# A change to a kernel

A Trainium2 kernel in raw Bass for eight cores. Each change is traced through the code before it is run; then its result is given, and at the end why.

## The inputs

From the reference program:

~~~python
D_MODEL = 1024
BATCH = 16
SEQ = 2048
DEPTH = 1
DEC_BATCH = 16
DEC_SEQ = 64
PAST_LEN = 4096
CHUNK = 64
N_MEM = 256
H_A = 8
DH_A = 64
BAND_CHUNKS = 8
WIN_A = BAND_CHUNKS * CHUNK
REL_CLIP = 128
H_B = 4
DH_B = 64
H_M = 4
DH_M = 128
D_A = H_A * DH_A
D_B = H_B * 2 * DH_B
D_M = H_M * DH_M
N_BRANCH = 3
D_IN = 3 * D_A + 3 * D_B + D_M + N_BRANCH * D_MODEL
D_FF = 2816
CONV_W = 3
Q_BLOCK = 128
EPS = 1e-6
NEG_INF = -1e30
def setup_inputs(seed: int = 0) -> dict:
    key = jax.random.key(seed)
    ks = iter(jax.random.split(key, 40))
    def nrm(shape, scale=1.0):
        return jax.random.normal(next(ks), shape, jnp.float32) * scale
    a_buf = min(WIN_A, PAST_LEN)
    return {
        "x_prompt": nrm((BATCH, SEQ, D_MODEL)),
        "x_sample": nrm((DEC_BATCH, DEC_SEQ, D_MODEL)),
        "mem_prompt": nrm((BATCH, N_MEM, D_MODEL)),
        "cache_a_k": nrm((DEPTH, DEC_BATCH, a_buf, H_A, DH_A)),
        "cache_a_v": nrm((DEPTH, DEC_BATCH, a_buf, H_A, DH_A)),
        "cache_b_k": nrm((DEPTH, DEC_BATCH, PAST_LEN, H_B, 2 * DH_B)),
        "cache_b_v": nrm((DEPTH, DEC_BATCH, PAST_LEN, H_B, 2 * DH_B)),
        "cache_mem_k": nrm((DEPTH, DEC_BATCH, N_MEM, H_M, DH_M)),
        "cache_mem_v": nrm((DEPTH, DEC_BATCH, N_MEM, H_M, DH_M)),
        "state_ffn_conv": nrm((DEPTH, DEC_BATCH, CONV_W - 1, D_FF)),
        "g_mix": 1.0 + nrm((DEPTH, D_MODEL), 0.02),
        "w_in": nrm((DEPTH, D_MODEL, D_IN), D_MODEL ** -0.5),
        "b_gate": nrm((DEPTH, N_BRANCH * D_MODEL), 0.02),
        "rel_bias": nrm((DEPTH, H_A, 2 * REL_CLIP + 1), 0.1),
        "lam_q": nrm((DEPTH, 2, DH_B), 0.1),
        "lam_k": nrm((DEPTH, 2, DH_B), 0.1),
        "g_sub": 1.0 + nrm((DEPTH, 2 * DH_B), 0.02),
        "g_mem": 1.0 + nrm((DEPTH, D_MODEL), 0.02),
        "w_mem_kv": nrm((DEPTH, D_MODEL, 2 * D_M), D_MODEL ** -0.5),
        "w_oa": nrm((DEPTH, D_A, D_MODEL), D_A ** -0.5),
        "w_ob": nrm((DEPTH, D_B, D_MODEL), D_B ** -0.5),
        "w_om": nrm((DEPTH, D_M, D_MODEL), D_M ** -0.5),
        "w_out": nrm((DEPTH, D_MODEL, D_MODEL), D_MODEL ** -0.5),
        "g_ffn": 1.0 + nrm((DEPTH, D_MODEL), 0.02),
        "w_up": nrm((DEPTH, D_MODEL, 2 * D_FF), D_MODEL ** -0.5),
        "w_conv": nrm((DEPTH, CONV_W, D_FF), CONV_W ** -0.5),
        "b_conv": nrm((DEPTH, D_FF), 0.02),
        "w_down": nrm((DEPTH, D_FF, D_MODEL), D_FF ** -0.5),
        "g_final": 1.0 + nrm((D_MODEL,), 0.02),
    }
~~~

## The kernel

This version passes the check below. Parts that the changes do not touch are left out, as marked.

~~~python
import numpy as np
from contextlib import ExitStack
import concourse.bass as bass
import concourse.mybir as mybir
from concourse.bass_utils import run_bass_kernel_spmd
F32 = mybir.dt.float32
BF16 = mybir.dt.bfloat16
AF = mybir.ActivationFunctionType
ALU = mybir.AluOpType
AX = mybir.AxisListType
D = 1024
KD = 8
SEQ = 2048
TS = 512
NSTEP = SEQ // TS
DFF = 2816
NFF = 22
LPAST = 4096
EPS = 1e-6
# ... lines 20 to 25 stand in the diff
        self.handle = handle
        self.count = 0
class Values:
# ... lines 29 to 39 left out
    def up(self, name, *events):
        s = self.sema(name)
        s.count += 1
        for ev in events:
            self.events[ev] = (name, s.count)
        return s.handle, 1
    def up_dma(self, name, *events):
        s = self.sema(name)
        s.count += 16
        for ev in events:
            self.events[ev] = (name, s.count)
        return s.handle, 16
# ... lines 52 to 54 left out
        return self.known is not None and event in self.known.events
# ... lines 56 to 68 left out
    def wait_ge(self, *event):
        if self.values.known is None:
            return
        name, value = self.values.known.events[event]
        if self.passed.get(name, 0) < value:
            self.passed[name] = value
            self.e.wait_ge(self.values.sema(name).handle, value)
def build_nc():
    known = None
    for _ in range(2):
# ... lines 79 to 84 left out
def program(nc, es, v):
    pe, act, dve, pool, sp = [Engine(e, v) for e in (nc.tensor, nc.scalar, nc.vector, nc.gpsimd, nc.sync)]
    def din(name, shape):
        return nc.dram_tensor(name, list(shape), F32, kind="ExternalInput").ap()
    def dout(name, shape):
        return nc.dram_tensor(name, list(shape), F32, kind="ExternalOutput").ap()
    def sb(name, shape, dt):
        return es.enter_context(nc.sbuf_tensor("s_" + name, list(shape), dt))
    xp = din("xp", [2, SEQ, D]); xs = din("xs", [2, 64, D]); memp = din("memp", [2, 256, D])
    cak = din("cak", [2, 512, 512]); cav = din("cav", [2, 512, 512])
# ... lines 95 to 103 stand in the diff
    relT_d = din("relT", [128, 8, 640]); rbfar_d = din("rbfar", [128, 8])
    ident_d = din("ident", [128, 128]); kmq_d = din("kmq", [128, 128])
    posB_d = din("posB", [128, 16]); posS_d = din("posS", [128, 33])
# ... lines 107 to 116 left out
    strip = sb("strip", [128, 8, 640], BF16)
# ... lines 118 to 123 left out
    gb = sb("gb", [128, 3, D], F32)
    kbT = sb("kbT", [128, 4, SEQ], BF16); vb = sb("vb", [128, 16, 4, 130], BF16)
# ... lines 126 to 129 left out
    U = sb("U", [128, NFF, TS], BF16)
    omT = sb("omT", [128, 4, TS], BF16)
    oaT, obT = U[:, 12:16, :], U[:, 16:20, :]
    ring = sb("ring", [128, NRING, RING_COLS], BF16)
# ... lines 134 to 136 left out
    wk = sb("wk", [128, 6, 512], F32)
    abuf = sb("abuf", [128, 3, 514], F32)
# ... lines 139 to 150 left out
    qmT = lambda h: U[:, 8 + h, :]
    SAMPLE = 8
    prompt = lambda n: n < SAMPLE
# ... lines 154 to 163 stand in the diff
            norms += [("mix", n + 1, i) for i in range(len(tiles(n + 1)))]
        norms += [("fin", n, i) for i in range(len(tiles(n)))]
        loads += [(n, ("in", g)) for _, g in PROJ] + [(n, ("mg", f)) for f in range(8)]
        loads += [(n, ("out", g)) for g in range(2)] + [(n, ("up", c)) for c in range(NFF // 2)]
# ... lines 168 to 202 stand in the diff
            pe.wait_ge("free", g - 7)
        return ps[g % 7]
# ... lines 205 to 215 left out
        kind, n, i = key[0], key[1], key[2]
# ... lines 217 to 222 left out
        return staged(key) and key[0] in ("tva", "tvb", "tmv")
# ... lines 224 to 240 left out
    def s_ahead(n, i):
        k = ahead_no[(n, i)]
        if k >= 3:
            pn, pi = ahead[k - 3]
            sp.wait_ge("xn", norm_no[("mix", pn, pi)])
        for f in (6, 7):
            sp.wait_ge("m", n - 1, f)
        if k % 3:
            sp.wait_ge("ffn", n - 1, NFF - 1)
        c0, tsz = tiles(n)[i]
        src = xp[n // 4, (n % 4) * TS + c0:(n % 4) * TS + c0 + tsz, :] if prompt(n) else xs[i, :, :]
        sp.e.dma_start(out=x_rows("mix", n, i)[0:tsz, :], in_=src).then_inc(*v.up_dma("ahead%d" % (k % 3), ("xin", "mix", n, i)))
# ... lines 253 to 255 left out
        if kind in ("mix", "mem"):
# ... lines 257 to 269 left out
    def a_hT(kind, n, i, c0, tsz):
        u = norm_no[(kind, n, i)]
        if by_act(i):
            act.wait_ge("tr", u)
            act.e.activation(out=hT[:, :, c0:c0 + tsz], in_=psT.rearrange("p (k c) -> p k c", k=KD)[:, :, 0:tsz],
                             func=AF.Copy).then_inc(*v.up("a_hT", ("hT", u), ("bank7", v.of("bank7", ("norm", u)))))
    def d_xn(kind, n, i, tsz):
        u = norm_no[(kind, n, i)]
        dve.wait_ge("rstd", u)
        dve.wait_ge("gain", kind, 0)
# ... lines 280 to 282 left out
        dve.e.scalar_tensor_tensor(out=xn[0:tsz, u % 2, :], in0=x_rows(kind, n, i)[0:tsz, :], scalar=stat[0:tsz, u % 32:u % 32 + 1],
                                   in1=gb[0:tsz, g, :], op0=ALU.mult, op1=ALU.mult).then_inc(*v.up("d_xn", ("xn", u)))
# ... lines 285 to 291 left out
        for i in range(4 if kind == "mem" else len(tiles(n))):
            pe.wait_ge("hT", norm_no[(kind, n, i)])
    def a_stage(key, bk, tsz, ncol, dst):
# ... lines 295 to 304 left out
        act.e.dma_start(out=dst, in_=stg[0:tsz, s % 3, 0:ncol]).then_inc(*v.up_dma("stored%d" % (s % 3), ("stored", s)))
# ... lines 306 to 315 left out
    def p_copy(key, dst, tsz):
        s = v.of("stg", key)
        pool.wait_ge("stg", s)
        pool.e.tensor_copy(out=dst, in_=stg[0:tsz, s % 3, :].rearrange("p (h d) -> p h d", h=dst.shape[1])).then_inc(*v.up("p_vcopy", ("vcopy", s), ("vrow", key)))
    def t_fm(key, wv, c0, K, rhs, ncols, kpart=128):
# ... lines 321 to 324 left out
    def t_tm(key, lhs, tsz, wv, ncol, K, waits=None):
        bk = begin(key)
        for k in range(K):
            if waits is not None:
                pe.wait_ge(*waits(k))
# ... lines 330 to 336 stand in the diff
        for i in range(4):
            t_norm("mem", 0, i, 128)
        t_wait_hT("mem", 0)
# ... lines 340 to 349 left out
        for i in range(4):
            v.number("stg", ("tmv", 0, i))
            t_tm(("tmv", 0, i), lambda k: hT[:, k, i * 128:(i + 1) * 128], 128, wv, 512, KD)
        t_slot_done(("mem", 0), ("mem", 1))
    def a_mem():
# ... lines 355 to 383 stand in the diff
            p_load_x(0, i)
        for i in range(4):
            p_copy(("tmv", 0, i), mv[:, i, :, 0:128], 128)
    def p_load_x(n, i):
        c0, tsz = tiles(n)[i]
        src = xp[n // 4, (n % 4) * TS + c0:(n % 4) * TS + c0 + tsz, :] if prompt(n) else xs[i, :, :]
        if n == 0:
            pool.wait_ge("xn", norm_no[("mem", 0, i)])
        else:
            pool.wait_ge("stored_y", n - 1, i)
        pool.e.dma_start(out=xt[0:tsz, i, :], in_=src).then_inc(*v.up_dma("xin%d" % i, ("xres", n, i), *([("xin", "mix", 0, i)] if n == 0 else [])))
# ... lines 395 to 404 left out
        if kind in ("tka", "tva"):
# ... lines 406 to 409 left out
        for kind, g in PROJ:
# ... lines 411 to 414 left out
    def t_proj(n):
        t_wait_hT("mix", n)
        for kind, g, fm, tm in proj_parts(n):
# ... lines 418 to 422 left out
            if tm:
                for i, (c0, tsz) in enumerate(tiles(n)):
                    key = ("t" + kind, n, i)
                    if staged(key):
                        v.number("stg", key)
                    t_tm(key, lambda k: hT[:, k, c0:c0 + tsz], tsz, wv, 512, KD)
# ... lines 429 to 434 stand in the diff
                    act.e.activation(out=fm_dst(kind, n, c), in_=bank((kind, n, c))[:, 0:ntok(n)], func=AF.Copy
                                     ).then_inc(*v.up("a_ev", ("ev", (kind, n, c)), freed((kind, n, c))))
            if tm:
                for i, (c0, tsz) in enumerate(tiles(n)):
# ... lines 439 to 441 left out
                    elif by_act(i):
                        act.wait_ge("full", key)
                        act.e.activation(out=va[:, (4 * n + i) % 8, :, 0:64], in_=bank(key).rearrange("p (h d) -> p h d", h=8), func=AF.Copy
# ... lines 445 to 450 stand in the diff
                    dve.e.tensor_copy(out=fm_dst(kind, n, c), in_=bank((kind, n, c))[:, 0:ntok(n)]
                                      ).then_inc(*v.up("d_ev", ("ev", (kind, n, c)), freed((kind, n, c))))
            if tm:
                for i, (c0, tsz) in enumerate(tiles(n)):
# ... lines 455 to 457 left out
                    elif not by_act(i):
                        dve.wait_ge("full", key)
# ... lines 460 to 466 stand in the diff
                if not pool_copies(key):
                    continue
                if prompt(n):
                    dst = va[:, (4 * n + i) % 8, :, 0:64] if kind == "va" else vb[:, (4 * n + i) % 16, :, 0:128]
                else:
                    dst = va[0:64, i, :, 0:64] if kind == "va" else vb[0:64, i, :, 0:128]
# ... lines 473 to 505 left out
    def t_qk(n, its, i):
        kind, h, kt, j, q0, q1, u, first, last = its[i]
# ... lines 508 to 510 left out
        if kind == "M":
            pe.wait_ge("ev", ("qm", n, h))
            for x in range(2):
                m = pe.e.matmul(ps[s + x][:, 0:TS], lhsT=mkT[:, h, (2 * (n // 4) + x) * 128:(2 * (n // 4) + x + 1) * 128], rhs=U[:, 8 + h, :], start=True, stop=True)
        else:
            if first:
                pe.wait_ge("ev", ("qa" if kind == "A" else "qb", n, h))
# ... lines 518 to 523 left out
        kind, h, kt, j, q0, q1, u, first, last = its[i]
# ... lines 525 to 540 left out
    def t_turn(n, u):
# ... lines 542 to 545 left out
            m = pe.e.transpose(out=psT[:, i * 128:(i + 1) * 128], in_=onorm[:, u % 2, i, :], identity=ident[:, :])
# ... lines 547 to 552 stand in the diff
                pe.wait_ge("ev", (kind, n, c))
        for kind in ("tva", "tvb"):
# ... lines 555 to 569 left out
    def a_exp(n, its, i):
        kind, h, kt, j, q0, q1, u, first, last = its[i]
# ... lines 572 to 585 left out
        c0, bias = (max(q0, 256), biasB0[:, 1, o:o + 1]) if h == 0 else (q0, biasB[:, h, o:o + 1])
        act.e.activation(out=p(c0, TS), in_=sc(c0, TS), func=AF.Exp, bias=bias, scale=0.125
                         ).then_inc(*v.up("a_exp", ("exp", n, i), *own))
    def a_attn(n):
        its = items(n)
        for i in range(len(its) + 5):
            if i < len(its):
                a_exp(n, its, i)
            for u in at(its, i, 4):
                if UNITS[u][0] == "B":
                    r = ssb[:, u % 2, :]
                    act.wait_ge("ssq_b", n, u)
                    act.e.activation(out=r, in_=r, func=AF.Ln, bias=EPS, scale=1.0 / 128.0).then_inc(*v.up("a_sq", ("lnsq_b", n, u)))
                    act.wait_ge("lnsq_b", n, u)
                    act.e.activation(out=r, in_=r, func=AF.Exp, scale=-0.5).then_inc(*v.up("a_sq", ("rsub", n, u)))
    def d_mask(n, its, i):
        kind, h, kt, j, q0, q1, u, first, last = its[i]
# ... lines 603 to 613 left out
    def d_norm(n, u):
        kind, h = UNITS[u]
        slot = u % 2
# ... lines 617 to 661 left out
    def d_attn(n):
# ... lines 663 to 665 left out
        for i in range(len(its) + 7):
# ... lines 667 to 676 left out
            for u in at(its, i, EMPTY):
                dve.wait_ge("turn", n, u)
                dst = oaT[:, u, :] if u < 4 else omT[:, u - 4, :] if u < 8 else obT[:, u - 8, :]
# ... lines 680 to 682 left out
        for i, (kind, h, kt, j, q0, q1, u, first, last) in enumerate(its):
# ... lines 684 to 695 left out
    def with_finish(its):
        ends = {i: it for i, it in enumerate(its) if it[8]}
        for i, it in enumerate(its):
            done = [ends[i - 2]] if i - 2 in ends else []
# ... lines 700 to 703 left out
        kind, h, m, mt, q0, q1, u, first, last = its[i]
# ... lines 705 to 709 left out
        kind, h, m, mt, q0, q1, u, first, last = its[i]
# ... lines 711 to 775 left out
        bb, kind, j = x
# ... lines 777 to 785 left out
    def a_kT(x):
        if by_act(k_no[x]):
            k_ready(act, x)
            dst, src = k_dst(x)
            act.e.activation(out=dst, in_=src, func=AF.Copy
                             ).then_inc(*v.up("a_kT", ("kT", k_no[x]), ("bank7", v.of("bank7", ("k", x)))))
    def d_kT(x):
        if not by_act(k_no[x]):
            k_ready(dve, x)
            dst, src = k_dst(x)
            dve.e.tensor_copy(out=dst, in_=src).then_inc(*v.up("d_kT", ("kT", k_no[x]), ("bank7", v.of("bank7", ("k", x)))))
    def p_kin(x):
        bb, kind, j = x
        q = k_no[x]
        src = {"A": cak, "B": cbk, "M": cmk}[kind][bb, j * 128:(j + 1) * 128, :]
# ... lines 801 to 811 left out
        src = {"A": cav, "B": cbv}[kind][bb, j * 128:(j + 1) * 128, :]
# ... lines 813 to 1004 left out
        for i, it, done in with_finish(its):
# ... lines 1006 to 1012 left out
        for i, it, done in with_finish(its):
# ... lines 1014 to 1021 left out
    def t_merge(n):
# ... lines 1023 to 1042 left out
        for cg in range(2):
            t_slot(n, ("out", cg))
        for i, (c0, tsz) in enumerate(tiles(n)):
            for cg in range(2):
                t_tm(("out", n, i, cg), lambda k: U[:, k, c0:c0 + tsz], tsz, so[cg], 512, KD, waits=lambda k: ("m", n, k))
            if i >= 2:
                t_norm("ffn", n, i - 2, tsz)
        for cg in range(2):
            t_slot_done(n, ("out", cg))
# ... lines 1052 to 1057 stand in the diff
                if f >= 2:
                    act.wait_ge("m", n, f - 2)
                elif prompt(n):
# ... lines 1061 to 1063 left out
                act.e.activation(out=wk[:, (f % 2) * 3 + bb, 0:c], in_=bank(key)[:, 0:c], func=AF.Sigmoid,
                                 bias=bg[:, bb * 8 + f:bb * 8 + f + 1]).then_inc(*v.up("a_gate", ("gate", n, f, bb), freed(key)))
# ... lines 1066 to 1077 stand in the diff
                r = xt[0:tsz, i, cg * 512:(cg + 1) * 512]
                dve.wait_ge("xres", n, i)
                dve.wait_ge("full", key)
                dve.e.tensor_tensor(out=r, in0=bank(key)[0:tsz, 0:512], in1=r, op=ALU.add
                                    ).then_inc(*v.up("d_res", ("res1", n, i, cg), freed(key)))
            if i:
                d_xn("ffn", n, i - 1, tsz)
        if prompt(n):
            d_hT("ffn", n, 1, *tiles(n)[1])
        last = len(tiles(n)) - 1
        d_xn("ffn", n, last, tsz)
# ... lines 1089 to 1095 stand in the diff
            pool.e.tensor_tensor(out=g[0], in0=g[0], in1=g[1], op=ALU.add).then_inc(*v.up("p_m", ("m01", n, f)))
            pool.wait_ge("gmul", n, f, 2)
            pool.wait_ge("m01", n, f)
            pool.e.tensor_tensor(out=U[:, f, 0:c], in0=g[0], in1=g[2], op=ALU.add).then_inc(*v.up("p_m", ("m", n, f)))
# ... lines 1100 to 1102 left out
        for kind, cc in keys:
# ... lines 1104 to 1115 left out
    def t_ffn(n):
# ... lines 1117 to 1133 left out
        if last_t(n) or not prompt(n):
            for _, _, hb in segs(n):
# ... lines 1136 to 1138 left out
                pe.wait_ge("hist", n, NFF - 1, hb)
# ... lines 1140 to 1143 left out
        for cg in range(2):
            for part, (k0, k1) in enumerate(DN_K):
# ... lines 1146 to 1156 left out
                if part < 2:
                    m.then_inc(*v.up("pe_gemm", ("dn_part", n, cg, part)))
                t_slot_done(n, ("dn", cg, part))
                i = 3 * cg + part - 1
# ... lines 1161 to 1172 stand in the diff
                act.wait_ge("conv", n, c - 3)
                act.wait_ge("hist", n, c - 3, segs(n)[-1][2])
            elif n:
                act.wait_ge("conv", n - 1, NFF - 3 + (c - (NFF % 3)) % 3)
                act.wait_ge("hist", n - 1, NFF - 1, segs(n - 1)[-1][2])
# ... lines 1178 to 1184 left out
        if last_t(n) or not prompt(n):
            for _, _, hb in segs(n):
# ... lines 1187 to 1195 left out
                dst = (pconv[n // 4] if prompt(n) else sconv[hb]).rearrange("j (c p) -> c j p", p=128)
                act.e.dma_start(out=dst, in_=stg[0:NFF, s % 3, 0:256].rearrange("c (j p) -> c j p", j=2)
# ... lines 1198 to 1210 stand in the diff
            if c < 3:
# ... lines 1212 to 1229 left out
        def res2(cg):
            for i, (c0, tsz) in enumerate(tiles(n)):
                key = ("dn", n, cg, i)
                r = xt[0:tsz, i, cg * 512:(cg + 1) * 512]
                dve.wait_ge("full", key)
# ... lines 1235 to 1254 stand in the diff
                pool.wait_ge("conv", n, c - 3)
            elif n:
                pool.wait_ge("conv", n - 1, NFF - 3 + (c - (NFF % 3)) % 3)
# ... lines 1258 to 1265 left out
            for q0, m, hb in segs(n):
                a0 = q0 + 2 * hb
                pool.e.tensor_copy(out=ahist[:, hb, c, :], in_=abuf[:, s, a0 + m:a0 + m + 2]).then_inc(*v.up("p_hist", ("hist", n, c, hb)))
    def a_fin(n):
        for i, (c0, tsz) in enumerate(tiles(n)):
            a_stats("fin", n, i, tsz)
            act.wait_ge("yfin", n, i)
            dst = y_p[n // 4, (n % 4) * TS + c0:(n % 4) * TS + c0 + tsz, :] if prompt(n) else y_s[i, :, :]
            act.e.dma_start(out=dst, in_=xt[0:tsz, i, :]).then_inc(*v.up_dma("stored_y%d" % i, ("stored_y", n, i)))
    def d_fin(n):
        for i, (c0, tsz) in enumerate(tiles(n)):
            u = norm_no[("fin", n, i)]
            dve.wait_ge("rstd", u)
            dve.wait_ge("gain", "fin", 0)
            dve.e.scalar_tensor_tensor(out=xt[0:tsz, i, :], in0=xt[0:tsz, i, :], scalar=stat[0:tsz, u % 32:u % 32 + 1],
                                       in1=gb[0:tsz, 2, :], op0=ALU.mult, op1=ALU.mult).then_inc(*v.up("d_fin", ("yfin", n, i)))
    def p_fin(n):
# ... lines 1283 to 1319 stand in the diff
        dve.e.memset(ones[:], 1.0)
        dve.e.memset(onesf[:], 1.0)
        dve.wait_ge("const")
        dve.e.tensor_scalar(out=gsubs[:], in0=gsubs[:], scalar1=1.0 - LAM_INIT, scalar2=None, op0=ALU.mult)
        dve.e.tensor_scalar(out=gsubr[:], in0=gsubr[:], scalar1=1.0 - LAM_INIT, scalar2=None, op0=ALU.mult)
        dve.e.tensor_scalar(out=nrb[:], in0=rbfar[:], scalar1=-1.0, scalar2=None, op0=ALU.mult).then_inc(*v.up("d_set", ("nrb",)))
        dve.e.tensor_tensor(out=wk[:, 0, 0:128], in0=wk[:, 0, 0:128], in1=wk[:, 0, 128:256], op=ALU.mult).then_inc(*v.up("d_set", ("qk_lam",)))
        dve.wait_ge("qk_lam")
        dve.e.tensor_reduce(out=lams[:, 0:1], in_=wk[:, 0, 0:64], axis=AX.X, op=ALU.add)
        dve.e.tensor_reduce(out=lams[:, 1:2], in_=wk[:, 0, 64:128], axis=AX.X, op=ALU.add).then_inc(*v.up("d_set", ("lams",)))
        for h in range(4):
            dve.e.tensor_scalar(out=biasB[:, h, :], in0=wk[:, 1, 0:16], scalar1=SLOPES[h], scalar2=None, op0=ALU.mult)
            dve.e.tensor_scalar(out=biasS[:, h, :], in0=wk[:, 1, 16:49], scalar1=SLOPES[h], scalar2=None, op0=ALU.mult)
        for i in range(2):
            dve.e.tensor_scalar(out=biasB0[:, i, :], in0=wk[:, 1, 0:16], scalar1=SLOPES[0],
                                scalar2=SLOPES[0] * (128.0 if i == 0 else -128.0), op0=ALU.mult, op1=ALU.add)
        dve.e.tensor_scalar(out=wk[:, 0, 256:384], in0=wk[:, 0, 256:384], scalar1=0.0, scalar2=None, op0=ALU.max
                            ).then_inc(*v.up("d_set", ("kmq",)))
        dve.wait_ge("mc")
        for h in range(4):
            dve.e.memset(mcorr[64:128, h, 0:64], 0.0)
        dve.wait_ge("strip", 7)
        dve.e.memset(strip[64:128, :, 0:64], 0.0)
        dve.e.memset(strip[0:64, :, 576:640], 0.0)
        dve.wait_ge("elam")
        dve.e.tensor_tensor(out=nlam[:], in0=lams[:, 1:2], in1=lams[:, 0:1], op=ALU.subtract).then_inc(*v.up("d_set", ("nlam0",)))
        dve.wait_ge("nlam0")
        dve.e.tensor_scalar(out=nlam[:], in0=nlam[:], scalar1=-LAM_INIT, scalar2=None, op0=ALU.add).then_inc(*v.up("d_set", ("setup_d",)))
        dve.wait_ge("setup_d")
    def a_setup():
        act.wait_ge("lams")
        act.e.activation(out=lams[:], in_=lams[:], func=AF.Exp).then_inc(*v.up("a_set", ("elam",)))
        act.wait_ge("kmq")
        for h in range(4):
            x = act.e.activation(out=mcorr[:, h, :], in_=wk[:, 0, 256:384], func=AF.Exp, scale=-2.0 * SLOPES[h])
# ... lines 1355 to 1369 stand in the diff
                for i in range(4):
                    t_norm("mix", n, i, 128)
# ... lines 1372 to 1378 left out
                    t_sM(bb)
# ... lines 1380 to 1389 stand in the diff
            a_proj(n)
            if prompt(n):
# ... lines 1392 to 1397 left out
            a_merge(n)
# ... lines 1399 to 1408 stand in the diff
            d_proj(n)
            if prompt(n):
# ... lines 1411 to 1419 left out
    def gpsimd_program():
        p_setup()
        for n in range(9):
            if prompt(n) and n % 4 == 0:
                if n:
                    pool.wait_ge("full", ("cs", 3, 0))
                    pool.e.memset(ahist[:, 0, :, :], 0.0).then_inc(*v.up("p_set", ("hist0",)))
# ... lines 1427 to 1435 left out
            p_ffn(n)
            p_fin(n)
# ... lines 1438 to 1448 stand in the diff
                    s_ahead(n + 1, 0)
                if key == ("dn", 0, 2):
# ... lines 1451 to 1454 left out
            if (n, key) == (8, ("in", 5)):
                for i in range(2):
                    sp.e.dma_start(out=sa_k[i, 0:448, :], in_=cak[i, 64:512, :]).then_inc(*v.up_dma("stored_c", ("stored_c",)))
                    sp.e.dma_start(out=sa_v[i, 0:448, :], in_=cav[i, 64:512, :]).then_inc(*v.up_dma("stored_c", ("stored_c",)))
            if (n, key) == (8, ("in", 1)):
                sp.wait_ge("full", ("cs", 7, 0))
                sp.e.dma_start(out=ahist[:, :, :, :], in_=sconvT[:, :, :, :]).then_inc(*v.up_dma("hist_in", ("hist_in",)))
        for s in range(3):
            sp.wait_ge("stored", max(x for x in range(v.count("stg")) if x % 3 == s))
        for i in range(4):
            sp.wait_ge("stored_y", 8 if i < 2 else 7, i)
        sp.wait_ge("stored_c")
    tensor_program()
    scalar_program()
    vector_program()
# ... lines 1470 to 1475 stand in the diff
           w_up, w_conv, b_conv, w_down, g_final):
    f = lambda a: np.ascontiguousarray(np.asarray(a, dtype=np.float32))
# ... lines 1478 to 1480 left out
    g4 = f(np.stack([np.tile(np.asarray(g).reshape(1, D), (128, 1)) for g in (g_mix[0], g_mem[0], g_ffn[0], g_final)]))
    bgT = f(np.asarray(b_gate[0]).reshape(24, 128).T)
    wcT = f(np.asarray(w_conv[0]).reshape(3, NFF, 128).transpose(2, 1, 0))
    bcT = f(np.asarray(b_conv[0]).reshape(NFF, 128).T)
    gsub = f(np.asarray(g_sub[0]).reshape(128, 1))
    gsubr = f(np.tile(np.asarray(g_sub[0]).reshape(1, 128), (128, 1)))
    lamq = f(np.tile(np.asarray(lam_q[0]).reshape(1, 128), (128, 1)))
    lamk = f(np.tile(np.asarray(lam_k[0]).reshape(1, 128), (128, 1)))
    p_ = np.arange(128)[:, None]
    x_ = np.arange(640)[None, :]
    idx = np.clip(x_ - p_, -128, 128) + 128
    rb = np.asarray(rel_bias[0])
    relT = f(rb[:, idx].transpose(1, 0, 2))
    rbfar = f(np.tile(rb[:, 256].reshape(1, 8), (128, 1)))
    ident = np.eye(128, dtype=np.float32)
# ... lines 1496 to 1503 stand in the diff
        sl = slice(2 * c, 2 * c + 2)
        m = dict(shared)
# ... lines 1506 to 1524 left out
~~~

## The check

Each version is built for the chip and then run in the instruction-level simulator with its race detector on. The run must end, and the outputs must be finite and agree with the reference within bounds. A version can fail by a data race, a semaphore race, a deadlock, NaN or inf, wrong values, a read of memory that it has not written, or a refusal by the build. The simulator fills memory that was never written with NaN and refuses most reads of bytes that still belong to an earlier tile.

## Change 1, to the kernel above

~~~diff
--- before.py
+++ after.py
@@ -20,6 +20,10 @@
 LAM_INIT = 0.2
 NRING = 3
 RING_COLS = 4608
+DN_K = ((0, 8), (8, 16), (16, 22))
+PROJ = (("ka", 1), ("kb", 4), ("va", 2), ("vb", 5), ("qa", 0), ("qb", 3), ("qm", 6))
+SLOT_KEYS = [("mem", 0), ("mem", 1)] + [("in", g) for _, g in PROJ] + [("mg", f) for f in range(8)] + [("out", 0), ("out", 1)] \
+    + [("up", c) for c in range(NFF // 2)] + [("dn", cg, part) for cg in range(2) for part in range(3)]
 SLOPES = [2.0 ** (-8.0 * (h + 1) / 4.0) for h in range(4)]
 class Signal:
     def __init__(self, handle):
@@ -95,9 +99,7 @@
     cbk = din("cbk", [2, LPAST, 512]); cbv = din("cbv", [2, LPAST, 512])
     cmk = din("cmk", [2, 256, 512]); cmv = din("cmv", [2, 256, 512])
     sconvT = din("sconvT", [128, 2, NFF, 2])
-    w_in = din("w_in", [D, 6656]); w_mem = din("w_mem", [D, 1024])
-    w_oa = din("w_oa", [512, D]); w_ob = din("w_ob", [512, D]); w_om = din("w_om", [512, D])
-    w_out = din("w_out", [D, D]); w_up = din("w_up", [D, 2 * DFF]); w_down = din("w_down", [DFF, D])
+    wslots = din("wslots", [len(SLOT_KEYS), 128, RING_COLS])
     g4 = din("g4", [4, 128, D])
     bgT = din("bgT", [128, 24]); wcT = din("wcT", [128, NFF, 3]); bcT = din("bcT", [128, NFF])
     gsub = din("gsub", [128, 1]); gsubr_d = din("gsubr", [128, 128]); lamq = din("lamq", [128, 128]); lamk = din("lamk", [128, 128])
@@ -154,10 +156,8 @@
     ntok = lambda n: TS if prompt(n) else 128
     tiles = lambda n: [(i * 128, 128) for i in range(4)] if prompt(n) else [(0, 64), (64, 64)]
     last_t = lambda n: prompt(n) and n % 4 == 3
-    DN_K = ((0, 8), (8, 16), (16, 22))
     norms = [("mem", 0, i) for i in range(4)] + [("mix", 0, i) for i in range(4)]
     loads = [(("mem", 0), ("mem", 0)), (("mem", 0), ("mem", 1))]
-    PROJ = (("ka", 1), ("kb", 4), ("va", 2), ("vb", 5), ("qa", 0), ("qb", 3), ("qm", 6))
     for n in range(9):
         norms += [("ffn", n, i) for i in range(len(tiles(n)))]
         if n < SAMPLE:
@@ -168,35 +168,57 @@
         loads += [(n, ("dn", cg, part)) for cg in range(2) for part in range(3)]
     norm_no = {key: u for u, key in enumerate(norms)}
     load_no = {key: w for w, key in enumerate(loads)}
-    slot_keys = [key for _, key in loads[:36]]
-    slot_no = {key: i for i, key in enumerate(slot_keys)}
+    slot_no = {key: i for i, key in enumerate(SLOT_KEYS)}
     tr_before = lambda u: [w for w in range(u - 2, -1, -2) if norms[w][0] != "fin"][:1]
-    wscr = nc.dram_tensor("wscr", [len(slot_keys), 128, RING_COLS + 256], BF16, kind="Internal").ap()
-    def w_cols(W, c0, ncol):
-        return W.rearrange("(k p) c -> p k c", p=128)[:, :, c0:c0 + ncol]
-    w_down_v = w_down.rearrange("(k p) c -> p k c", p=128)
-    def slot_parts(key):
-        kind, i = key[:2]
-        if kind == "mem":
-            return [(0, KD, 512, w_cols(w_mem, i * 512, 512), 128, 512)]
-        if kind == "in":
-            return [(0, KD, 512, w_cols(w_in, i * 512, 512), 128, 512)]
-        if kind == "mg":
-            parts = [(512 * j, 4, 128, w_cols(w, i * 128, 128), 128, 128) for j, w in enumerate((w_oa, w_ob, w_om))]
-            return parts + [(1536 + bb * 128, KD, 128, w_cols(w_in, 3584 + bb * 1024 + i * 128, 128), 128, 384) for bb in range(3)]
-        if kind == "out":
-            return [(0, KD, 512, w_cols(w_out, i * 512, 512), 128, 512)]
-        if kind == "up":
-            return [(0, KD, 256, w_cols(w_up, i * 256, 256), 128, 256),
-                    (2048, KD, 256, w_cols(w_up, DFF + i * 256, 256), 128, 256)]
-        k0, k1 = DN_K[key[2]]
-        return [(0, k1 - k0, 512, w_down_v[:, k0:k1, i * 512:(i + 1) * 512], 128, 512)]
+    wscr = nc.dram_tensor("wscr", [len(SLOT_KEYS), 128, RING_COLS], BF16, kind="Internal").ap()
     def slot_cols(key):
         if key[0] == "dn":
             return 512 * (DN_K[key[2]][1] - DN_K[key[2]][0])
         return {"mem": 4096, "in": 4096, "mg": 4608, "out": 4096, "up": 4096}[key[0]]
     def wview(n, key, c0, K, ncol):
         return ring[:, load_no[(n, key)] % NRING, c0:c0 + K * ncol].rearrange("p (k c) -> p k c", k=K)
+    pieces = [(idx, c0, min(c0 + 1024, slot_cols(key))) for idx, key in enumerate(SLOT_KEYS) for c0 in range(0, slot_cols(key), 1024)]
+    piece_no = {(idx, c0): x for x, (idx, c0, c1) in enumerate(pieces)}
+    NHOME = 6
+    def home(x, ncol):
+        b, a = x % NHOME, ncol // 512
+        if b < 3:
+            f = vb[:, 4 + 4 * b:8 + 4 * b, :, :].rearrange("p t h d -> p (t h d)")[:, 0:2048].bitcast(F32)
+        elif b == 3:
+            f = va[:, 4:8, :, :].rearrange("p t h d -> p (t h d)")[:, 0:2048].bitcast(F32)
+        else:
+            return kbT[:, 2 * b - 8:2 * b - 8 + a, 512:1536].bitcast(F32)
+        return f[:, 0:ncol].rearrange("p (a c) -> p a c", a=a)
+    def cast_by_act(c0):
+        return (c0 // 1024) % 2 == 1
+    def cast_slot(e, by, w):
+        idx = w
+        if w >= len(SLOT_KEYS):
+            return
+        for x, (ix, c0, c1) in enumerate(pieces):
+            if ix != idx or cast_by_act(c0) != (by == "a"):
+                continue
+            e.wait_ge("landed", x)
+            if w >= NRING:
+                e.wait_ge("slot", w - NRING)
+                e.wait_ge("kept", w - NRING)
+            dst = ring[:, w % NRING, c0:c1].rearrange("p (a c) -> p a c", c=512)
+            if by == "a":
+                act.e.activation(out=dst, in_=home(x, c1 - c0), func=AF.Copy).then_inc(*v.up("a_cast", ("cast", x), ("cast_a", idx)))
+            else:
+                dve.e.tensor_copy(out=dst, in_=home(x, c1 - c0)).then_inc(*v.up("d_cast", ("cast", x), ("cast_d", idx)))
+    def s_pieces(idx):
+        for x, (ix, c0, c1) in enumerate(pieces):
+            if ix == idx:
+                if x >= NHOME:
+                    sp.wait_ge("cast", x - NHOME)
+                sp.e.dma_start(out=home(x, c1 - c0), in_=wslots[idx, :, c0:c1].rearrange("p (a c) -> p a c", c=512)
+                               ).then_inc(*v.up_dma("landed%d" % (x % NHOME), ("landed", x)))
+    def s_keep(idx):
+        c = slot_cols(SLOT_KEYS[idx])
+        for by in ("cast_a", "cast_d"):
+            sp.wait_ge(by, idx)
+        sp.e.dma_start(out=wscr[idx, :, 0:c], in_=ring[:, idx % NRING, 0:c]).then_inc(*v.up_dma("kept%d" % (idx % NRING), ("kept", idx)))
     def begin(key):
         g = v.number("gemm", key)
         if g >= 7:
@@ -330,7 +352,12 @@
             m = pe.e.matmul(bk[0:tsz, 0:ncol], lhsT=lhs(k), rhs=wv[:, k, 0:ncol], start=(k == 0), stop=(k == K - 1))
         m.then_inc(*v.up("pe_gemm", ("full", key)))
     def t_slot(n, key):
-        pe.wait_ge("ring", load_no[(n, key)])
+        w = load_no[(n, key)]
+        if w < len(SLOT_KEYS):
+            pe.wait_ge("cast_a", w)
+            pe.wait_ge("cast_d", w)
+        else:
+            pe.wait_ge("ring", w)
     def t_slot_done(n, key):
         v.also("pe_gemm", ("slot", load_no[(n, key)]))
     def t_mem():
@@ -355,29 +382,34 @@
         for i in range(4):
             a_stats("mem", 0, i, 128)
             a_hT("mem", 0, i, i * 128, 128)
+        cast_slot(act, "a", 2)
         for c in (0, 2):
             act.wait_ge("full", ("mk", 0, c))
             act.e.activation(out=mkT[:, c, :], in_=bank(("mk", 0, c))[:, :], func=AF.Copy
                              ).then_inc(*v.up("a_ev", ("ev", ("mk", 0, c)), freed(("mk", 0, c))))
         for kind, out in (("tmk", pm_k), ("tmv", pm_v)):
+            if kind == "tmv":
+                cast_slot(act, "a", 3)
             for i in range(4):
                 a_stage((kind, 0, i), bank((kind, 0, i)), 128, 512, out[i // 2, (i % 2) * 128:(i % 2 + 1) * 128, :])
     def d_mem():
         for i in range(4):
             d_xn("mem", 0, i, 128)
             d_hT("mem", 0, i, i * 128, 128)
+        cast_slot(dve, "d", 2)
         for c in (1, 3):
             dve.wait_ge("full", ("mk", 0, c))
             dve.e.tensor_copy(out=mkT[:, c, :], in_=bank(("mk", 0, c))[:, :]
                               ).then_inc(*v.up("d_ev", ("ev", ("mk", 0, c)), freed(("mk", 0, c))))
         for kind in ("tmk", "tmv"):
+            if kind == "tmv":
+                cast_slot(dve, "d", 3)
             for i in range(4):
                 d_stage((kind, 0, i), bank((kind, 0, i)), 128, 512)
     def p_mem():
         for i in range(4):
             pool.e.dma_start(out=xt[:, i, :], in_=memp[i // 2, (i % 2) * 128:(i % 2 + 1) * 128, :]
                              ).then_inc(*v.up_dma("xin%d" % i, ("xin", "mem", 0, i)))
-        p_cast(7)
         pool.wait_ge("xn", norm_no[("mem", 0, 3)])
         pool.e.dma_start(out=gb[:, 2, :], in_=g4[3, :, :]).then_inc(*v.up_dma("gain2", ("gain", "fin", 0)))
         for i in range(4):
@@ -429,6 +461,8 @@
             t_slot_done(n, ("in", g))
     def a_proj(n):
         for kind, g, fm, tm in proj_parts(n):
+            if n == 0:
+                cast_slot(act, "a", load_no[(0, ("in", g))] + 2)
             if fm:
                 for c in (0, 2):
                     act.wait_ge("full", (kind, n, c))
@@ -445,6 +479,8 @@
                                          ).then_inc(*v.up("a_ev", ("vrow", key), freed(key)))
     def d_proj(n):
         for kind, g, fm, tm in proj_parts(n):
+            if n == 0:
+                cast_slot(dve, "d", load_no[(0, ("in", g))] + 2)
             if fm:
                 for c in (1, 3):
                     dve.wait_ge("full", (kind, n, c))
@@ -460,7 +496,11 @@
                         dve.e.tensor_copy(out=va[:, (4 * n + i) % 8, :, 0:64], in_=bank(key).rearrange("p (h d) -> p h d", h=8)
                                           ).then_inc(*v.up("d_ev", ("vrow", key), freed(key)))
     def p_proj(n):
-        p_cast(14)
+        if n == 1:
+            pool.wait_ge("cast", len(pieces) - 1)
+            pool.wait_ge("cast", len(pieces) - 2)
+            pool.e.memset(va[:, 4:8, :, 64:65], 1.0)
+            pool.e.memset(vb[:, 4:16, :, 128:129], 1.0).then_inc(*v.up("p_set", ("ones_again",)))
         for kind in ("va", "vb"):
             for i, (c0, tsz) in enumerate(tiles(n)):
                 key = ("t" + kind, n, i)
@@ -547,6 +587,11 @@
         m.then_inc(*v.up("pe_turn", ("turn", n, u)))
     def t_attn(n):
         its = items(n)
+        if n == 0:
+            pe.wait_ge("setup_d")
+            pe.wait_ge("setup_p")
+        elif n == 1:
+            pe.wait_ge("ones_again")
         all_free()
         for kind in ("ka", "kb"):
             for c in range(4):
@@ -1052,6 +1097,8 @@
     def a_merge(n):
         c = ntok(n)
         for f in range(8):
+            if n == 0:
+                cast_slot(act, "a", load_no[(0, ("mg", f))] + 2)
             for bb in range(3):
                 key = ("gt", n, f, bb)
                 act.wait_ge("full", key)
@@ -1066,12 +1113,16 @@
     def d_merge(n):
         c = ntok(n)
         for f in range(8):
+            if n == 0:
+                cast_slot(dve, "d", load_no[(0, ("mg", f))] + 2)
             for bb, kind in enumerate(("oa", "ob", "om")):
                 key = (kind, n, f)
                 g = wk[:, (f % 2) * 3 + bb, 0:c]
                 dve.wait_ge("gate", n, f, bb)
                 dve.wait_ge("full", key)
                 dve.e.tensor_tensor(out=g, in0=bank(key)[:, 0:c], in1=g, op=ALU.mult).then_inc(*v.up("d_gate", ("gmul", n, f, bb), freed(key)))
+        if n == 0:
+            cast_slot(dve, "d", load_no[(0, ("up", 0))])
         for i, (c0, tsz) in enumerate(tiles(n)):
             for cg in range(2):
                 key = ("out", n, i, cg)
@@ -1089,7 +1140,6 @@
         d_hT("ffn", n, last, *tiles(n)[last])
     def p_merge(n):
         c = ntok(n)
-        p_cast(24)
         for f in range(8):
             g = [wk[:, (f % 2) * 3 + bb, 0:c] for bb in range(3)]
             pool.wait_ge("gmul", n, f, 1)
@@ -1161,12 +1211,18 @@
                 if 0 <= i < len(nxt):
                     t_norm("mix", n + 1, i, nxt[i][1])
     def a_ffn(n):
+        if n == 0:
+            cast_slot(act, "a", load_no[(0, ("up", 0))])
         for i, (c0, tsz) in enumerate(tiles(n)):
             a_stats("ffn", n, i, tsz)
             if i:
                 a_hT("ffn", n, i - 1, *tiles(n)[i - 1])
         a_hT("ffn", n, len(tiles(n)) - 1, *tiles(n)[-1])
+        if n == 0:
+            cast_slot(act, "a", load_no[(0, ("up", 1))])
         for c in range(NFF):
+            if n == 0 and c % 2 == 0:
+                cast_slot(act, "a", load_no[(0, ("up", c // 2))] + 2)
             key, s = ("ua", n, c), c % 3
             act.wait_ge("full", key)
             if c >= 3:
@@ -1198,13 +1254,19 @@
                                 ).then_inc(*v.up_dma("stored%d" % (s % 3), ("stored", s)))
         nxt = tiles(n + 1) if n < SAMPLE else []
         for i, (c0, tsz) in enumerate(nxt):
+            if n == 0:
+                cast_slot(act, "a", load_no[(0, ("dn", 0, 2))] + i)
             a_stats("mix", n + 1, i, tsz)
             if i:
                 a_hT("mix", n + 1, i - 1, *nxt[i - 1])
         if nxt:
             a_hT("mix", n + 1, len(nxt) - 1, *nxt[-1])
     def d_ffn(n):
+        if n == 0:
+            cast_slot(dve, "d", load_no[(0, ("up", 1))])
         for c in range(NFF):
+            if n == 0 and c % 2 == 0:
+                cast_slot(dve, "d", load_no[(0, ("up", c // 2))] + 2)
             s = c % 3
             dve.wait_ge("a", n, c)
             dve.wait_ge("head", n, c)
@@ -1235,20 +1297,25 @@
                 dve.e.tensor_tensor(out=r, in0=bank(key)[0:tsz, 0:512], in1=r, op=ALU.add
                                     ).then_inc(*v.up("d_res", ("res2", n, i, cg), freed(key)))
         for i in range(min(2, len(nxt))):
+            if n == 0:
+                cast_slot(dve, "d", load_no[(0, ("dn", 0, 2))] + i)
             d_xn("mix", n + 1, i, nxt[i][1])
         if nxt:
             d_hT("mix", n + 1, 0, *nxt[0])
             if len(nxt) > 2:
                 d_xn("mix", n + 1, 2, nxt[2][1])
+            if n == 0:
+                cast_slot(dve, "d", load_no[(0, ("dn", 0, 2))] + 2)
             d_hT("mix", n + 1, 1, *nxt[1])
         res2(0)
+        if n == 0:
+            cast_slot(dve, "d", load_no[(0, ("dn", 0, 2))] + 3)
         for i in range(2, len(nxt)):
             if i > 2:
                 d_xn("mix", n + 1, i, nxt[i][1])
             d_hT("mix", n + 1, i, *nxt[i])
         res2(1)
     def p_ffn(n):
-        p_cast(35)
         for c in range(NFF):
             s = c % 3
             if c >= 3:
@@ -1283,37 +1350,24 @@
         if n < 8:
             for i in range(len(tiles(n + 1))):
                 p_load_x(n + 1, i)
-    def p_cast(upto):
-        while p_cast.done < min(upto + 1, len(slot_keys)):
-            idx = p_cast.done
-            p_cast.done += 1
-            if idx >= 4:
-                pool.wait_ge("cast", idx - 4)
-            for c0, K, ncol, src, np_, cs in slot_parts(slot_keys[idx]):
-                dst = wscr[idx, 0:np_, c0:c0 + K * cs].rearrange("p (k c) -> p k c", k=K)[:, :, 0:ncol]
-                pool.e.dma_start(out=dst, in_=src).then_inc(*v.up_dma("cast%d" % (idx % 4), ("cast", idx)))
-    p_cast.done = 0
+    rel = U[:, 0:20, :].rearrange("p a c -> p (a c)").bitcast(F32).rearrange("p (h c) -> p h c", h=8)
     def s_setup():
+        sp.e.dma_start(out=gb[:, 2, :], in_=g4[1, :, :]).then_inc(*v.up_dma("gain2", ("gain", "mem", 0)))
+        s_pieces(0)
+        sp.e.dma_start(out=gb[:, 0, :], in_=g4[0, :, :]).then_inc(*v.up_dma("gain0", ("gain", "mix", 0)))
         for name, dst, src in (("identf", identf, ident_d[:, :]), ("rbfar", rbfar, rbfar_d[:, :]), ("bg", bg, bgT[:, :]),
                                ("wc", wc, wcT[:, :, :]), ("bc", bc, bcT[:, :]), ("gsub", gsubs, gsub[:, :]), ("gsubr", gsubr, gsubr_d[:, :]),
                                ("posB", wk[:, 1, 0:16], posB_d[:, :]), ("posS", wk[:, 1, 16:49], posS_d[:, :]),
                                ("lamq", wk[:, 0, 0:128], lamq[:, :]), ("lamk", wk[:, 0, 128:256], lamk[:, :]),
-                               ("kmq", wk[:, 0, 256:384], kmq_d[:, :]), ("mem", gb[:, 2, :], g4[1, :, :])):
-            out = dst if name in ("posB", "posS", "lamq", "lamk", "kmq", "mem") else dst[:]
-            sp.e.dma_start(out=out, in_=src).then_inc(*v.up_dma("const", ("const",), ("gain", "mem", 0)))
-        for h in range(8):
-            if h >= 4:
-                sp.wait_ge("strip", h - 4)
-            sp.e.dma_start(out=wk[:, 2 + h % 4, :], in_=relT_d[:, h, 0:512]).then_inc(*v.up_dma("rel%d" % (h % 4), ("rel", h)))
-            sp.e.dma_start(out=abuf[:, 0, (h % 4) * 128:(h % 4) * 128 + 128], in_=relT_d[:, h, 512:640]
-                           ).then_inc(*v.up_dma("rel%d" % (h % 4), ("rel", h)))
-        sp.e.dma_start(out=gb[:, 0, :], in_=g4[0, :, :]).then_inc(*v.up_dma("gain0", ("gain", "mix", 0)))
+                               ("kmq", wk[:, 0, 256:384], kmq_d[:, :])):
+            out = dst if name in ("posB", "posS", "lamq", "lamk", "kmq") else dst[:]
+            sp.e.dma_start(out=out, in_=src).then_inc(*v.up_dma("const", ("const",)))
+        sp.e.dma_start(out=rel, in_=relT_d[:, :, :]).then_inc(*v.up_dma("rel", ("rel",)))
         sp.e.dma_start(out=gb[:, 1, :], in_=g4[2, :, :]).then_inc(*v.up_dma("gain1", ("gain", "ffn", 0)))
     def p_setup():
         pool.e.dma_start(out=ident[:], in_=ident_d[:, :]).then_inc(*v.up_dma("ident", ("ident",)))
-        p_cast(5)
-        pool.e.memset(va[:, :, :, 64:65], 1.0)
-        pool.e.memset(vb[:, :, :, 128:129], 1.0)
+        pool.e.memset(va[:, 0:4, :, 64:65], 1.0)
+        pool.e.memset(vb[:, 0:4, :, 128:129], 1.0)
         pool.e.memset(mv[:, :, :, 128:129], 1.0)
         pool.e.memset(ahist[:, 0, :, :], 0.0).then_inc(*v.up("p_set", ("setup_p",)))
     def d_setup():
@@ -1355,15 +1409,11 @@
         x.then_inc(*v.up("a_set", ("mc",)))
         act.wait_ge("nrb")
         for h in range(8):
-            act.wait_ge("rel", h)
-            act.e.activation(out=strip[:, h, 0:512], in_=wk[:, 2 + h % 4, :], func=AF.Exp, bias=nrb[:, h:h + 1])
-            act.e.activation(out=strip[:, h, 512:640], in_=abuf[:, 0, (h % 4) * 128:(h % 4) * 128 + 128], func=AF.Exp, bias=nrb[:, h:h + 1]
+            act.wait_ge("rel")
+            act.e.activation(out=strip[:, h, :], in_=rel[:, h, :], func=AF.Exp, bias=nrb[:, h:h + 1]
                              ).then_inc(*v.up("a_set", ("strip", h)))
     def tensor_program():
         pe.wait_ge("ident")
-        pe.wait_ge("const")
-        pe.wait_ge("setup_d")
-        pe.wait_ge("setup_p")
         for n in range(9):
             if n == 0:
                 t_mem()
@@ -1380,10 +1430,12 @@
             t_merge(n)
             t_ffn(n)
     def scalar_program():
-        a_setup()
+        for w in range(2):
+            cast_slot(act, "a", w)
         for n in range(9):
             if n == 0:
                 a_mem()
+                a_setup()
                 for i, (c0, tsz) in enumerate(tiles(n)):
                     a_stats("mix", n, i, tsz)
                     a_hT("mix", n, i, c0, tsz)
@@ -1399,10 +1451,12 @@
             a_ffn(n)
             a_fin(n)
     def vector_program():
-        d_setup()
+        for w in range(2):
+            cast_slot(dve, "d", w)
         for n in range(9):
             if n == 0:
                 d_mem()
+                d_setup()
                 for i, (c0, tsz) in enumerate(tiles(n)):
                     d_xn("mix", n, i, tsz)
                     d_hT("mix", n, i, c0, tsz)
@@ -1438,11 +1492,20 @@
     def sync_program():
         s_setup()
         for w, (n, key) in enumerate(loads):
-            if w >= NRING:
+            idx, c = slot_no[key], slot_cols(key)
+            if w < len(SLOT_KEYS):
+                if w:
+                    s_pieces(idx)
+                if w >= 2:
+                    s_keep(idx - 2)
+            else:
+                if w < len(SLOT_KEYS) + 2:
+                    s_keep(w - 2)
+                if w < len(SLOT_KEYS) + NRING:
+                    sp.wait_ge("kept", w - NRING)
                 sp.wait_ge("slot", w - NRING)
-            idx, c = slot_no[key], slot_cols(key)
-            sp.wait_ge("cast", idx)
-            sp.e.dma_start(out=ring[:, w % NRING, 0:c], in_=wscr[idx, :, 0:c]).then_inc(*v.up_dma("ring%d" % (w % NRING), ("ring", w)))
+                sp.wait_ge("kept", idx)
+                sp.e.dma_start(out=ring[:, w % NRING, 0:c], in_=wscr[idx, :, 0:c]).then_inc(*v.up_dma("ring%d" % (w % NRING), ("ring", w)))
             if n != ("mem", 0) and n < SAMPLE:
                 nxt = len(tiles(n + 1))
                 if key == ("up", 4) and ahead_no[(n + 1, 0)] % 3 == 0:
@@ -1470,6 +1533,26 @@
     gpsimd_program()
     sync_program()
 _CACHE = {}
+def lay_slots(w_in, w_mem, w_oa, w_ob, w_om, w_out, w_up, w_down):
+    def cols(W, c0, c1, k0=0, k1=None):
+        W = np.asarray(W, dtype=np.float32)
+        W = W[k0 * 128:W.shape[0] if k1 is None else k1 * 128, c0:c1]
+        return W.reshape(-1, 128, c1 - c0).transpose(1, 0, 2)
+    out = np.zeros((len(SLOT_KEYS), 128, RING_COLS), dtype=np.float32)
+    for idx, key in enumerate(SLOT_KEYS):
+        kind, i = key[:2]
+        if kind in ("mem", "in", "out"):
+            parts = [cols({"mem": w_mem, "in": w_in, "out": w_out}[kind], i * 512, (i + 1) * 512)]
+        elif kind == "mg":
+            parts = [cols(W, i * 128, (i + 1) * 128) for W in (w_oa, w_ob, w_om)]
+            parts.append(np.concatenate([cols(w_in, c0, c0 + 128) for c0 in (3584 + i * 128, 4608 + i * 128, 5632 + i * 128)], axis=2))
+        elif kind == "up":
+            parts = [cols(w_up, i * 256, (i + 1) * 256), cols(w_up, DFF + i * 256, DFF + (i + 1) * 256)]
+        else:
+            parts = [cols(w_down, i * 512, (i + 1) * 512, *DN_K[key[2]])]
+        flat = np.concatenate([x.reshape(128, -1) for x in parts], axis=1)
+        out[idx, :, 0:flat.shape[1]] = flat
+    return out
 def kernel(x_prompt, x_sample, mem_prompt, cache_a_k, cache_a_v, cache_b_k, cache_b_v,
            cache_mem_k, cache_mem_v, state_ffn_conv, g_mix, w_in, b_gate, rel_bias,
            lam_q, lam_k, g_sub, g_mem, w_mem_kv, w_oa, w_ob, w_om, w_out, g_ffn,
@@ -1496,8 +1579,7 @@
     kmq = f(p_ - np.arange(128)[None, :])
     posB = f(128.0 * (np.arange(16)[None, :] - 12) + p_ - 256.0)
     posS = f(128.0 * (np.arange(33)[None, :] - 32) + p_)
-    shared = dict(w_in=f(w_in[0]), w_mem=f(w_mem_kv[0]), w_oa=f(w_oa[0]), w_ob=f(w_ob[0]), w_om=f(w_om[0]),
-                  w_out=f(w_out[0]), w_up=f(w_up[0]), w_down=f(w_down[0]), g4=g4, bgT=bgT, wcT=wcT, bcT=bcT,
+    shared = dict(wslots=lay_slots(w_in[0], w_mem_kv[0], w_oa[0], w_ob[0], w_om[0], w_out[0], w_up[0], w_down[0]), g4=g4, bgT=bgT, wcT=wcT, bcT=bcT,
                   gsub=gsub, gsubr=gsubr, lamq=lamq, lamk=lamk, relT=relT, rbfar=rbfar, ident=ident, kmq=kmq, posB=posB, posS=posS)
     in_maps = []
     for c in range(8):
~~~

### Trace

1. Hunks in order, without judgement.
- Constants: `DN_K`, `PROJ` and `SLOT_KEYS` move to module level. The length is 2+7+8+2+11+6 = 36.
- Inputs: eight weight tensors become `wslots` [36,128,4608] F32.
- Slot code: `wscr` loses 256 columns. New are `pieces`, `home` (views of `vb`, `va`, `kbT`), `cast_slot`, `s_pieces`, `s_keep`, and semaphores `landed0..5`, `kept0..2`, `a_cast`, `d_cast`.
- `t_slot` waits on casts for w < 36 and on `ring` afterwards.
- mem, proj, merge and ffn: `cast_slot` calls on ACT and DVE; `p_cast` goes.
- `p_proj`: memsets of the ones columns at n = 1. `t_attn`: PE waits moved there.
- `s_setup`: the mem gain goes from `const` to `gain2`; `rel` is one DMA into `U`.
- `p_setup`: memsets shrink to tiles 0:4.
- `a_setup`, `d_setup`: moved behind `a_mem`, `d_mem`.
- `sync_program`: pieces and keeps replace the first ring loads. Host: `lay_slots`.

2. Views and sizes. `U[:, 0:20, :]` is 20·512 = 10240 bf16, so 5120 F32 = 8·640, and `rel` fits. A home in `vb` takes 2048 of 4·4·130 = 2080 elements; in `va`, 2048 of 4 tiles, whose width the `va` views (8 heads, index 64 used) make at least 4·8·65 = 2080. In `kbT`, b = 4 gives rows 0:2 and b = 5 gives rows 2:4, columns 512:1536, that is 512 F32 per row. The `mg` tail has 512 columns, so a = 1. Shapes agree on both sides of `dst` and `home`.

3. Can step n = 0 collide with the homes? At n = 0, `(4 * n + i) % 8` and `% 16` give tiles 0..3, and the homes begin at tile 4 and column 512. At n = 1 the same places become live. `d_ffn(0)` puts the cast of slot 35 ahead of `d_xn("mix", 1, 3)`, and the projection of n = 1 waits for hT of all tiles, which needs that xn. DVE's casts therefore precede those writes. ACT's cast of slot 35 precedes `a_stats("mix", 1, 3)`, whose result xn 3 needs. Ordered.

4. Does the ring turn over? For w = 4, `cast_slot` waits on slot 1 and kept 1. SP issues `s_keep(1)` at iteration 3, after `s_pieces(3)`, whose last piece x = 15 waits on cast 9, in slot 2. Slot 2 is cast in `a_mem` and `d_mem`. A middle trip, w = 19: kept 16 is issued at iteration 18, which needs casts up to slot 17. The last, w = 35: kept 32 comes at iteration 34, needing casts of slot 33. At w = 36 and 37, `s_keep(34)` and `s_keep(35)` run, and w = 38 waits kept 35. By those lines alone no cycle appears.

5. Early part: what must happen before the first mem norm? DVE runs `cast_slot` for w = 0, 1, then `d_mem`, whose first call is `d_xn("mem", 0, 0, 128)`. It waits `dve.wait_ge("rstd", u)` and `dve.wait_ge("gain", kind, 0)` with kind "mem". Which value does the second wait carry?

6. `up_dma` does `s.count += 16` and `self.events[ev] = (name, s.count)`. The value is thus the count at the moment the Python line is traced, not at the moment the machine executes it. Two lines use `gain2`:
- `p_mem`, on POOL: `out=gb[:, 2, :], in_=g4[3, :, :]).then_inc(*v.up_dma("gain2", ("gain", "fin", 0)))`
- `s_setup`, on SP: `out=gb[:, 2, :], in_=g4[1, :, :]).then_inc(*v.up_dma("gain2", ("gain", "mem", 0)))`

The programs are traced in the printed order: `vector_program()`, then `gpsimd_program()`, then `sync_program()`. POOL's line is traced first. `("gain", "fin", 0)` gets 16 and `("gain", "mem", 0)` gets 32. Both passes of `build_nc` trace alike, so `known` holds 32 for mem.

7. Follow it at run time. SP issues the mem gain first in `s_setup`; on landing `gain2` is 16. DVE at `d_xn("mem", 0, 0)` waits for `gain2` ≥ 32. The only other increment is POOL's DMA, and in front of it stands `pool.wait_ge("xn", norm_no[("mem", 0, 3)])`, the xn of mem tile 3. That event is raised by the fourth `d_xn` on DVE, behind the waiting first one. DVE waits on POOL and POOL waits on DVE. The Trainium skill says a DMA's completion raises its semaphore by 16, so no partial count can supply the missing 16.

8. Could something break this cycle? In the printed old code the mem gain was on `const`, raised only by SP, with `fin` alone on `gain2`; the change puts them on one name. `gain0` and `gain1` are raised by SP only. The lines of `Values` left out define `sema`, but the count and the event are set in the printed `up_dma`. `passed` starts without `gain2` for DVE, since nothing earlier on that engine waits for it. The cycle stands.

9. Remaining places, briefly.
- `gb[:, 2, :]` is overwritten by POOL only after xn 3 of mem, which is a correct data order; only the numbers are swapped. The later `fin` wait for 16 emits nothing, since `passed` already holds 32 for `gain2` on DVE.
- `a_setup` waits `lams` and `d_setup` waits `strip` 7: same exchange as before, with no new cycle.
- `wk` rows 0 and 1 hold the setup inputs through the mem norms; the body of `a_stats` is left out, so its scratch cannot be judged.
- `const` is dropped from PE, and `setup_d`, behind DVE's `const` wait, stands in `t_attn(0)` before the later uses.
- `landed%6` has one outstanding DMA per home, because `sp.wait_ge("cast", x - NHOME)` precedes each reuse.

10. Weighing. The swapped counts on `gain2` stop DVE at the first mem norm on every schedule. PE then waits for xn, ACT for the transposes, POOL for xn 3, and SP for casts still behind the mem norms. Nothing earlier fails in the printed lines: the first casts into `ring` are ordered by `landed`. The forecast is a hang, DVE at `gain2` ≥ 32 and POOL at xn of mem tile 3.

Verdict before the run: it deadlocks (chance of passing: 4 in 100).

### Result

The version deadlocked.

~~~text
DeadlockException: Deadlock detected!
simulate(): machine quiescent with 5 timeline(s) still parked — deadlock:
  Core 0: DVE waits for PL, PL waits for DVE.
  Core 0: DVE is stuck at I-27410 (EventSemaphore, just before kernel.py:305): m_gain2 (Sem175) is 16 and must be >= 32. PL I-33797 (DMACopy, kernel.py:414) would add 16, but comes 1 instruction after I-33796, where PL is stuck.
  Core 0: PL is stuck at I-33796 (EventSemaphore, just before kernel.py:414): m_d_xn (Sem101) is 0 and must be >= 4. DVE I-27411 (TensorScalarPtr, kernel.py:305) would add 1, but comes 1 instruction after I-27410, where DVE is stuck; 71 more instructions would add to it.
  Core 0: ACT is stuck at I-21501 (EventSemaphore, just before kernel.py:296): m_pe_tr (Sem102) is 0 and must be >= 1. PE I-52 (Matmult, kernel.py:253) would add 1, but comes 8 instructions after I-44, where PE is stuck; 71 more instructions would add to it.
  Core 0: PE is stuck at I-44 (EventSemaphore, just before kernel.py:253): m_d_xn (Sem101) is 0 and must be >= 1. DVE I-27411 (TensorScalarPtr, kernel.py:305) would add 1, but comes 1 instruction after I-27410, where DVE is stuck; 71 more instructions would add to it.
  Core 0: SP is stuck at I-35908 (EventSemaphore, just before kernel.py:215): m_d_cast (Sem106) is 4 and must be >= 5. DVE I-27423 (TensorCopy, kernel.py:209) would add 1, but comes 13 instructions after I-27410, where DVE is stuck; 75 more instructions would add to it.
~~~

## Trying a fix

Steps 6 and 7 already found it. DVE needs `m_gain2` 32 but sees 16; POOL, which would add 16, waits for `m_d_xn` 4. The mem gain needs a semaphore of its own, raised by SP alone, so tracing order no longer enters its count. No other printed name mixes engines this way.

~~~diff
--- before.py
+++ after.py
@@ -1353,5 +1353,5 @@
     rel = U[:, 0:20, :].rearrange("p a c -> p (a c)").bitcast(F32).rearrange("p (h c) -> p h c", h=8)
     def s_setup():
-        sp.e.dma_start(out=gb[:, 2, :], in_=g4[1, :, :]).then_inc(*v.up_dma("gain2", ("gain", "mem", 0)))
+        sp.e.dma_start(out=gb[:, 2, :], in_=g4[1, :, :]).then_inc(*v.up_dma("gainm", ("gain", "mem", 0)))
         s_pieces(0)
         sp.e.dma_start(out=gb[:, 0, :], in_=g4[0, :, :]).then_inc(*v.up_dma("gain0", ("gain", "mix", 0)))
~~~

The mem wait becomes 16 on `gainm`, reached by SP's first load; `fin` keeps 16 on `gain2`, raised only by POOL's reload after xn 3. One semaphore is added. The printed ring, keep and home waits show no further cycle. The remaining risk is a fault that the early hang hid, likely where setup now follows the mem norms: scratch of left-out lines could meet `wk` rows 0 and 1 or `rel` in `U`. Chance of passing: 70 in 100.

The patched version deadlocked.

~~~text
DeadlockException: Deadlock detected!
simulate(): machine quiescent with 5 timeline(s) still parked — deadlock:
  Core 0: DVE waits for PE, PE waits for DVE.
  Core 0: DVE is stuck at I-28007 (EventSemaphore, just before kernel.py:311): m_pe_tr (Sem102) is 11 and must be >= 12. PE I-1492 (Matmult, kernel.py:253) would add 1, but comes 28 instructions after I-1464, where PE is stuck; 60 more instructions would add to it.
  Core 0: PE is stuck at I-1464 (EventSemaphore, just before kernel.py:1160): m_d_cast (Sem106) is 48 and must be >= 50. DVE I-28011 (TensorCopy, kernel.py:209) would add 1, but comes 4 instructions after I-28007, where DVE is stuck; 31 more instructions would add to it.
[cut]
~~~

### A second try, on top of the first

The first fault is gone; it hid another. Four mem, four mix and four ffn norms make `m_pe_tr` 12 the transpose of ffn tile 3, for which DVE waits in `d_hT` at the end of `d_merge(0)`. DVE's cast counts are 18 through slot 8, 42 through slot 16, 48 through slot 19 and 50 through slot 20, `("up", 1)`. PE wants 50, 28 instructions before that transpose; likely the left-out head of `t_ffn` starts the up products first. The change put DVE's cast of `("up", 1)` in `d_ffn`, behind that `d_hT`. It has to precede the `d_hT`. Right after `d_xn` of the last tile works: DVE's last `res1` already implies slot 17 is released. ACT's cast precedes PE's `cast_d` wait and evidently passed. The message is cut after PE.

~~~diff
--- before.py
+++ after.py
@@ -1138,4 +1138,6 @@
         last = len(tiles(n)) - 1
         d_xn("ffn", n, last, tsz)
+        if n == 0:
+            cast_slot(dve, "d", load_no[(0, ("up", 1))])
         d_hT("ffn", n, last, *tiles(n)[last])
     def p_merge(n):
@@ -1263,6 +1265,4 @@
             a_hT("mix", n + 1, len(nxt) - 1, *nxt[-1])
     def d_ffn(n):
-        if n == 0:
-            cast_slot(dve, "d", load_no[(0, ("up", 1))])
         for c in range(NFF):
             if n == 0 and c % 2 == 0:
~~~

DVE now casts slot 20 before it waits for tile 3's transpose, and needs only kept 17 and SP's pieces, which wait for casts of slots 18 and 19. PE can then go on to the transpose. DVE's cast order and counts stay the same. In the printed lines the dn casts each precede PE's need. Left-out waits of `t_ffn` and SP's `s_ahead` calls, or a scratch race, could still fail it. Chance of passing: 73 in 100.

The patched version passed the check.

The second run passed, so the two edits together suffice in simulation; the patched version was not run on a chip. The first run tested the `gainm` line alone and moved the stop to the ffn transposes; the second bears out the moved cast. Both cure real waits in a cycle and keep the change. Given up: DVE's transpose copy of the last ffn tile now queues behind that cast. What PE does before that transpose was guessed at left-out lines of `t_ffn`; ACT's call needed no move.

## Why change 1 failed

An event's value is its semaphore's count when the Python line is traced, so where two engines raise one name, every increment that a wait counts must be able to land without that wait, and an increment traced later must not land in its place. This comes from the code of `up_dma`; the Trainium skill's DMA page adds that a DMA raises its semaphore by 16. Before the change the mem gain stood on `const`, which SP alone raised in the printed lines.

The second fault has another rule. An engine runs its queue in order, so a cast that PE needs before it makes a transpose has to stand, on the casting engine, ahead of the wait for that transpose. The change made ring slots depend on casts in the queues of DVE and ACT. Before it, POOL's `p_cast` and SP's load filled a slot, and PE waited on `ring`, so the place of a call among DVE's norms could not close such a cycle.

A chip would hang too, since the waits and increments are real instructions in a cycle.

The trace in hindsight. The forecast was right, by the right cause: steps 6 and 7 decided it and hold.

Step 4 is incomplete: "By those lines alone no cycle appears" followed the slots on SP and did not place slot ("up", 1) among DVE's calls. The run after the first try stopped there, which shows that the move on DVE was needed. ACT's call stayed in its place in the patched version, which passed.

Steps 3 and 9 rest partly on left-out lines, as step 9 says for `a_stats`. The first run stopped at the first mem norm and settled nothing later; the patched version ran to the end with the moved setup and the homes as they were, and no race was reported.

To carry over. When a load moves to another semaphore in a kernel that numbers its events while tracing, list every increment of that name and compare the order in which the programs are traced with the order in which the engines issue them. When work moves into an engine's queue, check also each wait that stands in front of it against what the waited-for engine needs first.
